# A change to a kernel

A Trainium2 kernel in Tile. Each change is traced through the code before it is run; then its result is given, and at the end why.

## The inputs

From the reference program:

~~~python
D_MODEL = 1024
BATCH = 1
SEQ = 256
DEPTH = 1
PLE_DIM = 256
D_CONF = D_MODEL // 2
D_SC = D_MODEL // 2
N_GROUPS_CONF = 8
N_GROUPS_SC = 8
CONF_KERNEL = 31
SC_KERNEL = 3
FFN_KERNEL = 3
D_FF = 2816
EPS = 1e-6
W_IN_COLS = 2 * D_CONF + 3 * D_SC + 2 * D_MODEL
HEAD_DIM = 64
SWA_Q_HEADS = 8
SWA_KV_HEADS = 2
SWA_GROUP = SWA_Q_HEADS // SWA_KV_HEADS
WINDOW = 128
DIFF_HEADS = 4
DIFF_V_DIM = 2 * HEAD_DIM
SWA_WIDTH = SWA_Q_HEADS * HEAD_DIM
DIFF_WIDTH = DIFF_HEADS * DIFF_V_DIM
MIX_WIDTH = SWA_WIDTH + DIFF_WIDTH
QA_COLS = SWA_Q_HEADS * HEAD_DIM
KA_COLS = SWA_KV_HEADS * HEAD_DIM
VA_COLS = SWA_KV_HEADS * HEAD_DIM
QB_COLS = DIFF_HEADS * 2 * HEAD_DIM
KB_COLS = DIFF_HEADS * 2 * HEAD_DIM
VB_COLS = DIFF_HEADS * DIFF_V_DIM
IN_COLS = QA_COLS + KA_COLS + VA_COLS + QB_COLS + KB_COLS + VB_COLS
Q_BLOCK = 128
D_FF_2 = 4 * D_MODEL
CONV_WIDTH = 3
_drawn_inputs = setup_inputs
def setup_inputs(seed=0):
    out = dict(first_inputs(seed))
    for name, value in second_inputs(seed + 1).items():
        if name != "x":
            out[name + "_2"] = value
    return out
def setup_inputs(seed=0):
    import zlib
    import numpy as np
    out = dict(_drawn_inputs(seed))
    spreads = {}
    factors = {'b_gate': 8.0,
     'ln_a_b': 4.768,
     'conv_f_b': 4.076,
     'g_ple': 5.335,
     'diff_lq1_2': 6.161,
     'diff_lk1_2': 5.218,
     'conv_b_2': 3.421,
     'diff_lq2_2': 64.0,
     'diff_lk2_2': 64.0}
    for name, (base, spread) in spreads.items():
        noise = np.random.default_rng([zlib.crc32(name.encode()), seed]).standard_normal(out[name].shape)
        drawn = base * np.exp(spread * noise) if base else spread * noise
        out[name] = __import__('jax').numpy.asarray(drawn.astype(out[name].dtype))
    for name, factor in factors.items():
        out[name] = (out[name] * factor).astype(out[name].dtype)
    return out
~~~

## The kernel

This version passes the check below. Parts that the changes do not touch are left out, as marked.

~~~python
import heapq
import math
from contextlib import ExitStack
import numpy as np
import concourse.bass as bass
import concourse.tile as tile
from concourse import mybir
from concourse._compat import with_exitstack
from concourse.masks import make_identity
F32 = mybir.dt.float32
F32R = mybir.dt.float32r
AF = mybir.ActivationFunctionType
ALU = mybir.AluOpType
AX = mybir.AxisListType
P = 128
T = 256
DM = 1024
# ... lines 18 to 20 left out
GROUP = 8
# ... lines 22 to 36 left out
def _order():
# ... lines 38 to 40 left out
    for c in range(0, 16, 2):
        o["gate", c] = _blocks("w_in", (20 + c,), r8) + _blocks("w_in", (21 + c,), r8)
    for c in range(4):
# ... lines 44 to 50 stand in the diff
                o[n, 0] = _blocks(n, range(4), r8)
                del o[n, 2]
    def ffn(up, down, n, lag, first, whole):
# ... lines 54 to 93 left out
GROUPS = _groups()
# ... lines 95 to 103 left out
VOFF = {}
_o = 0
for _n, _w in VECS:
    VOFF[_n] = _o
    _o += _w
NV = _o
def _dist():
# ... lines 111 to 113 left out
    prev = (q + P - k).astype(np.float32)
    prev_w = np.where(q + P - k < 128, prev, -NEG).astype(np.float32)
# ... lines 116 to 124 stand in the diff
        except StopIteration:
# ... lines 126 to 134 stand in the diff
            moved = False
            for i, (c, g) in enumerate(self.waiting):
                if c():
                    del self.waiting[i]
# ... lines 139 to 172 stand in the diff
        return f"{s}{uid[0]}"
    class Bank:
        def __init__(self):
            self.t = ps.tile([P, 512], F32, tag="ps", name=nm("ps"))
            self.open = False
        def __getitem__(self, k):
            return self.t[k]
        def half(self, i):
            return self.t[:, i * T : (i + 1) * T]
        def pair(self):
            return self.t.rearrange("p (a t) -> p a t", a=2)
        def first(self):
            r = not self.open
            self.open = True
            return r
    NC = 79
    def cf():
        return ap.tile([P, T], F32, tag="c", name=nm("cf"), bufs=NC)
    def cr():
        return ap.tile([P, T], F32R, tag="c", name=nm("cr"), bufs=NC)
    def pair():
        return ap.tile([P, 2, T], F32, tag="pair", name=nm("pair"), bufs=10)
    def small(n, tag="small", bufs=12):
        return ap.tile([P, n], F32, tag=tag, name=nm(tag), bufs=bufs)
    raw, split = {}, {}
    offs = [0]
# ... lines 199 to 233 stand in the diff
        i += n
        if i == len(GROUPS[g]):
            split.pop(g)
# ... lines 237 to 239 left out
    def mmul(o, lhsT, rhs, first, last, cost=None):
        TE.matmul(o, lhsT=lhsT, rhs=rhs, start=first, stop=last, skip_group_check=True)
    def run(key, dst, xs, lastk, hook=None):
        for n, b in enumerate(ORDER[key]):
            _, k, m = b
            if hook:
                hook(n, k)
            if xs[k] is None:
# ... lines 248 to 272 stand in the diff
    G.memset(ones, 1.0)
    ones512 = cpool.tile([P, P], F32, name="ones512")
    G.memset(ones512, 1.0 / 512)
    means = {}
    for d in (1024, 512, 128):
        m = cpool.tile([P, 1], F32, name=f"mean{d}")
        G.memset(m, 1.0 / d)
        means[d] = m
# ... lines 281 to 286 stand in the diff
    def split_scaled(src, scale_ap):
        hi, lo = cr(), cr()
        S.activation(hi, src, AF.Identity, scale=scale_ap)
        V.scalar_tensor_tensor(lo, src, scale_ap, hi.bitcast(F32), op0=ALU.mult, op1=ALU.subtract)
        return hi, lo
    def split_plain(src):
        hi, lo = cr(), cr()
        S.copy(hi, src)
# ... lines 295 to 308 stand in the diff
            t = cf()
            S.activation(t, src, AF.Square, **kw)
            self.add(t)
        def done(self):
            return self.left == 0
        def mean(self, q, d, col=0):
            for h in range(2):
                TE.matmul(
# ... lines 317 to 323 stand in the diff
        r = small(n)
        G.tensor_tensor(r, v, mh[:, :n], op=ALU.pow)
        return r
    def diag(r2):
        d = cf()
        for h in range(2):
            V.tensor_scalar(d[:, h * P : (h + 1) * P], ident, r2[:, h : h + 1], None, op0=ALU.mult)
# ... lines 331 to 349 stand in the diff
    def need(box):
        if box[0] is None:
            plan.until(lambda: box[0] is not None)
        return box[0]
    def bc2(r):
        return r.unsqueeze(1).to_broadcast([P, 2, T])
    def evac_pair(q, r):
        u = pair()
        V.tensor_tensor(u, q.pair(), bc2(r), op=ALU.mult)
        return u
    s1, r1 = Sum(8), [None]
    xs = [None] * 8
    def take_x(c):
        hi, lo = cr(), cr()
# ... lines 364 to 396 stand in the diff
            V.tensor_tensor(t, qs[c].half(1), r, op=ALU.mult)
            S.activation(t, t, AF.Sigmoid)
# ... lines 399 to 404 stand in the diff
            av.append(o)
        del sg
        for c in range(4):
# ... lines 408 to 414 stand in the diff
                V.scalar_tensor_tensor(
# ... lines 416 to 461 stand in the diff
        plan.spawn(sc_task(c, q, qb))
# ... lines 463 to 509 stand in the diff
            yp[j + i] = t
    for j in range(0, 8, 2):
# ... lines 512 to 527 stand in the diff
        plan.spawn(mix_task(j, q))
# ... lines 529 to 542 stand in the diff
    plan.spawn(res_task(0, qs[0], s2, h2, "g_ffn"))
    plan.spawn(res_task(2, qs[1], s2, h2, "g_ffn"))
    del qs
    for j in (4, 6):
        q = Bank()
        run(("w_o", j), {j: (q, 0), j + 1: (q, 1)}, mix, 7)
        plan.spawn(res_task(j, q, s2, h2, "g_ffn"))
    def ffn_first(up, first, n, h, evac, r):
        qs = [Bank() for _ in range(first)]
        dst = {}
        for j in range(first):
            dst[j], dst[n + j] = (qs[j], 0), (qs[j], 1)
        run((up, 0), dst, h, 7)
        need(r)
        for j in range(first):
# ... lines 558 to 573 stand in the diff
    for j in range(2, 22):
        q = Bank()
        run(("w_up", j), {j: (q, 0), 22 + j: (q, 1)}, h2, 7)
        plan.spawn(f1_task(j, q))
        if j >= LAG1:
            run(("w_down", j - LAG1), ddst, f, 21)
# ... lines 580 to 587 left out
    gfp = small(8, "gfp", 1)
    V.tensor_tensor(
        gfp, vt[:, VOFF["g_final"] : VOFF["g_final"] + 8],
        vt[:, VOFF["attn_pre_g_2"] : VOFF["attn_pre_g_2"] + 8], op=ALU.mult,
    )
# ... lines 593 to 614 stand in the diff
    qs = [Bank(), Bank()]
    run(("w_ple_gate", 0), {m: (qs[m // 2], m % 2) for m in range(4)}, h3, 7)
    need(r3)
    plan.spawn(ple_task(0, qs[0]))
    plan.spawn(ple_task(2, qs[1]))
    del qs
    for j in (4, 6):
        q = Bank()
        run(("w_ple_gate", j), {j: (q, 0), j + 1: (q, 1)}, h3, 7)
        plan.spawn(ple_task(j, q))
    rqp = pair()
    r45 = small(2, "r45", 1)
# ... lines 627 to 652 stand in the diff
        S.copy(t, q[:, T:])
        rx[0] = t
# ... lines 655 to 678 stand in the diff
    ee = small(2, "ee", 1)
    nlam = small(1, "nlam", 1)
# ... lines 681 to 700 stand in the diff
    plan.spawn(v_task(vq))
    del vq
# ... lines 703 to 713 stand in the diff
        V.tensor_reduce(m3, t.rearrange("p (a k) -> p a k", a=3), axis=AX.X, op=ALU.max)
        nm2 = small(2, "nm2", 8)
        V.tensor_tensor(m3[:, 1:2], m3[:, 1:2], m3[:, 2:3], op=ALU.max)
        if sink is not None:
# ... lines 718 to 738 stand in the diff
    q = Bank()
    run("qa", {0: (q, 0), 4: (q, 1)}, h4, 7)
    def o1(u):
        qa[0], ka[0] = u[:, 0, :], u[:, 1, :]
    plan.spawn(qk_evac(q, rqp, o1))
    q = Bank()
    run("qb", {1: (q, 0), 2: (q, 1)}, h4, 7)
    def o2(u):
        qa[1], qa[2] = u[:, 0, :], u[:, 1, :]
    plan.spawn(qk_evac(q, bc2(rqp[:, 0, :]), o2))
# ... lines 749 to 755 stand in the diff
    plan.spawn(qc_task(q))
    mix = [None] * 8
    pw = [[None] * 4, [None] * 4]
    def swa_head(g, c):
        h = g * 4 + c
        yield lambda: qa[c] is not None
        box = []
        plan.spawn(softmax_task(qa[c], ka[0], g * 64, 0, SLOPES[h], vec1("swa_sinks_2", h), box))
        yield lambda: len(box) > 0
        t, rs = box[0]
# ... lines 766 to 768 left out
        pw[g][c] = pn
    def swa_task():
# ... lines 771 to 830 stand in the diff
                V.scalar_tensor_tensor(
# ... lines 832 to 896 stand in the diff
        plan.spawn(diff_task(h, q))
        del q
    ob = [Bank() for _ in range(4)]
    odst = {m: (ob[m // 2], m % 2) for m in range(8)}
    for k in range(8):
        run(("w_out_2", k), odst, mix, 7)
    s7, r7 = Sum(8), [None]
# ... lines 904 to 908 left out
    for p in range(4):
        sq = ap.tile([P, 512], F32, tag="pT", name=nm("pT"), bufs=4)
# ... lines 911 to 917 left out
    for h in range(2):
        TE.matmul(q6[:, h : h + 1], lhsT=acc6[:, h * P : (h + 1) * P], rhs=means[DM], start=True, stop=True)
    for p in range(4):
        u = pair()
        for i in range(2):
# ... lines 923 to 929 stand in the diff
            for i in range(2):
                j = 2 * p + i
                t = cf()
                V.tensor_tensor(t, og[p][:, i, :], x[j], op=ALU.add)
# ... lines 934 to 949 stand in the diff
                S.copy(xt[b][p // 2][:, p % 2, :], z.half(b))
            del z
    plan.spawn(x5_task())
# ... lines 953 to 969 stand in the diff
    def run_down(k):
        if f[k] is None:
            plan.until(lambda: f[k] is not None)
# ... lines 973 to 979 stand in the diff
                cs = slice(i * 512, (i + 1) * 512)
# ... lines 981 to 990 stand in the diff
        run(("w_up_2", j), {j: (q, 0), 32 + j: (q, 1)}, h7, 7)
        plan.spawn(f2_task(j, q))
# ... lines 993 to 996 left out
    for tt in range(2):
        sm = small(2)
        for i in range(2):
            t = ap.tile([P, 512], F32, tag="pT", name=nm("pT"), bufs=4)
# ... lines 1001 to 1007 left out
        m = small(1)
        V.tensor_tensor(m, sm[:, :1], sm[:, 1:], op=ALU.add)
        V.tensor_scalar(m, m, 1.0 / DM, EPS, op0=ALU.mult, op1=ALU.add)
        r = small(1)
        G.tensor_tensor(r, m, mh[:, :1], op=ALU.pow)
# ... lines 1013 to 1019 stand in the diff
def _host(inputs):
    a = {k: np.asarray(v) for k, v in inputs.items()}
    mats = {k: a[k].reshape(a[k].shape[-2:]) for k in a if k.startswith("w_")}
    win2 = mats["w_in_2"]
    cols = QA_PERM + list(range(512, 2304))
# ... lines 1025 to 1034 left out
    vec = np.empty((P, NV), np.float32)
# ... lines 1036 to 1043 left out
    xT = np.ascontiguousarray(a["x"].reshape(T, 8, P).transpose(1, 2, 0))
    pT = np.ascontiguousarray(a["p"].reshape(T, 2, P).transpose(1, 2, 0))
    gpost = np.ascontiguousarray(np.broadcast_to(a["ffn_post_g_2"].reshape(1, DM), (P, DM)))
    return {"w": w, "xT": xT, "pT": pT, "vec": vec, "dist": _dist(), "gpost": gpost}
def kernel(**inputs):
# ... lines 1049 to 1052 left out
    args = [
# ... lines 1054 to 1062 left out
~~~

## The check

Each version is built for the chip and then run in the instruction-level simulator with its race detector on. The run must end, and the outputs must be finite and agree with the reference within bounds. A version can fail by a data race, a semaphore race, a deadlock, NaN or inf, wrong values, a read of memory that it has not written, or a refusal by the build. The simulator fills memory that was never written with NaN and refuses most reads of bytes that still belong to an earlier tile. Tile gives a tile its slot at its first write; tiles of one tag take their slots in the order in which the code first writes them, while other ready work may be reordered; a deadlock over slots is found when the kernel is built. The race detector takes semaphore waits and drains, with what follows from them, as order. Queue order serves between TensorE's matmuls and transposes, except in the row-tile case below; on another engine it does not order a compute instruction's write after an earlier compute instruction's read, whatever the distance. It also counts as data races, when nothing orders them, two engines on one PSUM bank and 32-partition quadrant, reads included; two matmuls from different row tiles of one tiling mode into one bank and quadrant; and two Pool instructions in which different Q7 cores both read or both write the same 16 partitions, the cores being counted from each operand's start partition. A wait on an engine's compute instruction covers its earlier compute instructions. Most reads of SBUF or PSUM bytes last written under another tensor's name are refused, padding included.

## Change 1, to the kernel above

~~~diff
--- before.py
+++ after.py
@@ -44,7 +44,7 @@
         o["sc", c] = (
             _blocks("w_in", (12 + c,), r8) + _blocks("w_in", (16 + c,), r8) + _blocks("w_in", (8 + c,), r8)
         )
-    for n, nk in (("w_b_out", 4), ("w_ple", 2), ("w_a_out", 4), ("w_o", 8)):
+    for n, nk in (("w_ple", 2), ("w_b_out", 4), ("w_a_out", 4), ("w_o", 8)):
         for j in range(0, 8, 2):
             o[n, j] = _blocks(n, (j,), range(nk)) + _blocks(n, (j + 1,), range(nk))
             if n == "w_o" and j == 2:
@@ -116,9 +116,34 @@
     return np.ascontiguousarray(
         np.stack([np.concatenate([diag, prev_w, diag], 1), np.concatenate([diag, prev, diag], 1)], 1)
     )
+ACT_SETS = (AF.Sigmoid, AF.Silu, AF.Gelu_apprx_tanh, AF.Exp)
+LOG = []
 class Plan:
     def __init__(self):
-        self.t, self.heap, self.waiting, self.n, self.busy = 0.0, [], [], 0, False
+        self.clock = dict.fromkeys(("pe", "dve", "act", "pool", "dma"), 0.0)
+        self.written, self.read = {}, {}
+        self.now, self.heap, self.waiting, self.fill, self.n, self.busy = 0.0, [], [], [], 0, False
+        self.table = None
+    def at(self, tiles):
+        return max([self.written.get(t.tensor.name, 0.0) for t in tiles], default=0.0)
+    def op(self, eng, cost, outs, ins):
+        names = [t.tensor.name for t in outs]
+        start = max(self.clock[eng], self.at(ins) + (0.08 if eng == "pe" else 0.0))
+        for n in names:
+            start = max(start, self.read.get(n, 0.0))
+            if eng != "pe":
+                start = max(start, self.written.get(n, 0.0))
+        end = start + cost
+        LOG.append((eng, names[0], start, end))
+        self.clock[eng] = end
+        lat = {"pe": 0.2, "dma": 1.9}.get(eng, 0.13)
+        for n in names:
+            self.written[n] = end + (lat if eng != "pe" else 0.2)
+        for t in ins:
+            self.read[t.tensor.name] = max(self.read.get(t.tensor.name, 0.0), end)
+        if eng == "pe":
+            self.now = max(self.now, end)
+        return end
     def spawn(self, gen):
         try:
             y = next(gen)
@@ -126,9 +151,12 @@
             return
         if callable(y):
             self.waiting.append((y, gen))
+        elif y == "fill":
+            self.fill.append(gen)
         else:
             self.n += 1
-            heapq.heappush(self.heap, (self.t + y, self.n, gen))
+            at = self.now + y if isinstance(y, (int, float)) else self.at(y) - 0.15
+            heapq.heappush(self.heap, (at, self.n, gen))
     def _ready(self):
         moved = True
         while moved:
@@ -139,34 +167,94 @@
                     self.spawn(g)
                     moved = True
                     break
-    def tick(self, cost):
-        self.t += cost
+    def work(self, until=0.0, free=False):
         if self.busy:
             return
         self.busy = True
         self._ready()
-        while self.heap and self.heap[0][0] <= self.t:
-            self.spawn(heapq.heappop(self.heap)[2])
+        while True:
+            if self.heap and self.heap[0][0] <= max(self.now, until):
+                at, _, g = heapq.heappop(self.heap)
+                self.now = max(self.now, at)
+                self.spawn(g)
+            elif self.fill and self.clock["dve"] < max(self.now, until) + 0.1:
+                self.now = max(self.now, min(until, self.clock["dve"]))
+                self.spawn(self.fill.pop(0))
+            else:
+                break
             self._ready()
         self.busy = False
     def until(self, cond):
         self.busy = True
         self._ready()
         while not cond():
-            at, _, g = heapq.heappop(self.heap)
-            self.t = max(self.t, at)
-            self.spawn(g)
+            if self.heap and not (self.fill and self.clock["dve"] < self.heap[0][0]):
+                at, _, g = heapq.heappop(self.heap)
+                self.now = max(self.now, at)
+                self.spawn(g)
+            else:
+                self.now = max(self.now, self.clock["dve"])
+                self.spawn(self.fill.pop(0))
             self._ready()
         self.busy = False
+class Engine:
+    def __init__(self, plan, name, eng):
+        self.plan, self.name, self.eng = plan, name, eng
+    def __getattr__(self, op):
+        f = getattr(self.eng, op)
+        def call(*args, **kw):
+            r = f(*args, **kw)
+            out = kw["out"] if "out" in kw else args[0]
+            outs = [out] + [kw[k] for k in ("accum_out",) if k in kw]
+            rest = list(args[0 if "out" in kw else 1 :]) + [kw[k] for k in kw if k not in ("out", "accum_out")]
+            ins = [a for a in rest if hasattr(a, "tensor")]
+            self.plan.op(self.name, self.cost(op, out, ins, args, kw), outs, ins)
+            return r
+        return call
+    def cost(self, op, out, ins, args, kw):
+        n = math.prod(out.shape[1:])
+        p = sum(1 for a in ins if math.prod(a.shape[1:]) == 1)
+        if self.name == "pe":
+            if op == "transpose":
+                return 0.107
+            if ins[0].tensor.dtype == F32R:
+                return 0.0025 + n / 2400
+            return 0.2 if n == 1 else n / 600
+        if self.name == "act":
+            c = 0.1 + 0.00083 * n + 0.095 * p + (0.1 if "accum_out" in kw else 0.0)
+            func = args[2] if op == "activation" else None
+            if func in ACT_SETS and func != self.plan.table:
+                self.plan.table = func
+                c += 1.28
+            return c
+        if self.name == "pool":
+            if kw.get("op") == ALU.pow:
+                return 0.07 + 0.28 * n
+            return 0.14 + 0.00213 * n
+        if self.name == "dma":
+            return 0.1 + 128 * 4 * n / 360e3
+        if op == "tensor_reduce":
+            n = math.prod(ins[0].shape[1:])
+        if op == "reciprocal":
+            return 0.07 + 0.0063 * n
+        if op == "tensor_scalar" and ins[0].tensor.name[:2] != "ps":
+            return 0.11 + 0.00053 * n
+        return 0.067 + 0.00105 * n + (0.06 if op == "scalar_tensor_tensor" else 0.0)
 @with_exitstack
 def block_kernel(ctx: ExitStack, tc: tile.TileContext, w, xT, pT, vec, dist, gpost, out):
     nc = tc.nc
-    V, S, G, TE = nc.vector, nc.scalar, nc.gpsimd, nc.tensor
+    plan = Plan()
+    V, S, G, TE, D = (
+        Engine(plan, n, e)
+        for n, e in (
+            ("dve", nc.vector), ("act", nc.scalar), ("pool", nc.gpsimd), ("pe", nc.tensor), ("dma", nc.sync)
+        )
+    )
     cpool = ctx.enter_context(tc.tile_pool(name="cpool", bufs=1))
     wpool = ctx.enter_context(tc.tile_pool(name="wpool", bufs=3))
     ap = ctx.enter_context(tc.tile_pool(name="ap", bufs=1))
     ps = ctx.enter_context(tc.tile_pool(name="ps", bufs=8, space=bass.MemoryType.PSUM))
-    plan = Plan()
+    ctx.enter_context(tc.manual_schedule())
     uid = [0]
     def nm(s):
         uid[0] += 1
@@ -199,35 +287,49 @@
     for g in GROUPS:
         offs.append(offs[-1] + len(g))
     nload, nsplit, pos = [0], [0], [0, 0]
-    LEAD = 4
-    pool_lo = [False]
+    LEAD, HL = 4, 6
+    pool_lo = [0]
+    def ring(tag, i, bufs, dtype):
+        t = wpool.tile([P, GROUP * P], dtype, tag=tag, name=f"{tag}{i}", bufs=bufs)
+        names[tag, i] = t.tensor.name
+        old = names.pop((tag, i - bufs), None)
+        plan.read[t.tensor.name] = plan.read.get(old, 0.0)
+        return t
+    names = {}
+    POOL_LO = 8
     def load_to(g):
         while nload[0] <= min(g, len(GROUPS) - 1):
             i = nload[0]
             n = len(GROUPS[i])
-            t = wpool.tile([P, GROUP * P], F32, tag="raw", name=f"raw{i}", bufs=4)
+            t = ring("raw", i, 4, F32)
             src = w[offs[i] * P * P : offs[i + 1] * P * P].rearrange("(p f) -> p f", p=P)
-            nc.sync.dma_start(out=t[:, : n * P], in_=src)
+            D.dma_start(out=t[:, : n * P], in_=src)
             raw[i] = t
             nload[0] += 1
+    def split_task(i):
+        n = len(GROUPS[i]) * P
+        t = raw.pop(i)
+        yield [t]
+        hi = ring("hi", i, HL, F32R)
+        S.copy(hi[:, :n], t[:, :n])
+        yield [hi]
+        lo = ring("lo", i, HL, F32R)
+        e = G if pool_lo[0] and i % 8 < pool_lo[0] else V
+        e.tensor_tensor(lo[:, :n], t[:, :n], hi[:, :n].bitcast(F32), op=ALU.subtract)
+        split[i] = (hi, lo)
+        if i >= 4:
+            load_to(i + 4)
     def split_to(g):
         while nsplit[0] <= min(g, len(GROUPS) - 1):
-            i = nsplit[0]
-            load_to(i)
-            n = len(GROUPS[i]) * P
-            t = raw.pop(i)
-            hi = wpool.tile([P, GROUP * P], F32R, tag="hi", name=f"hi{i}", bufs=6)
-            lo = wpool.tile([P, GROUP * P], F32R, tag="lo", name=f"lo{i}", bufs=6)
-            e = G if pool_lo[0] and i % 2 else V
-            S.copy(hi[:, :n], t[:, :n])
-            e.tensor_tensor(lo[:, :n], t[:, :n], hi[:, :n].bitcast(F32), op=ALU.subtract)
-            split[i] = (hi, lo)
+            load_to(nsplit[0])
+            plan.spawn(split_task(nsplit[0]))
             nsplit[0] += 1
     def block(b, n=1):
         g, i = pos
         if i == 0:
             split_to(g + LEAD)
-            load_to(g + LEAD + 4)
+            if g not in split:
+                plan.until(lambda: g in split)
         assert GROUPS[g][i] == b, (GROUPS[g][i], b)
         hi, lo = split[g]
         r = (hi[:, i * P : (i + n) * P], lo[:, i * P : (i + n) * P])
@@ -248,25 +350,20 @@
                 plan.until(lambda: xs[k] is not None)
             wh, wl = block(b)
             xh, xl = xs[k]
+            plan.work(plan.at((wh, wl, xh, xl)))
             bank, i = dst[m]
             o = bank.half(i)
             mmul(o, wh, xh, bank.first(), False)
             mmul(o, wh, xl, False, False)
             mmul(o, wl, xh, False, k == lastk)
-            plan.tick(0.3276)
     vt = cpool.tile([P, NV], F32, name="vt")
     gm = cpool.tile([P, 8], F32, name="gm")
     x = [cf() for _ in range(8)]
-    nc.scalar.dma_start(out=gm, in_=vec[:, VOFF["g_mix"] : VOFF["g_mix"] + 8])
-    nc.sync.dma_start(out=x[0], in_=xT[0])
+    D.dma_start(out=gm, in_=vec[:, VOFF["g_mix"] : VOFF["g_mix"] + 8])
+    D.dma_start(out=x[0], in_=xT[0])
     load_to(2)
-    nc.sync.dma_start(out=x[1], in_=xT[1])
+    D.dma_start(out=x[1], in_=xT[1])
     load_to(3)
-    for c in range(2, 8):
-        nc.sync.dma_start(out=x[c], in_=xT[c])
-        if c == 2:
-            load_to(4)
-    nc.sync.dma_start(out=vt, in_=vec)
     ident = cpool.tile([P, P], F32, name="ident")
     make_identity(nc, ident)
     ones = cpool.tile([P, P], F32, name="ones")
@@ -281,6 +378,8 @@
     mh = cpool.tile([P, 8], F32, name="mh")
     G.memset(mh, -0.5)
     dt = cpool.tile([P, 2, 3 * P], F32, name="dt")
+    def preload(func):
+        S.activation(small(1, "pre", 1), mh[:, :1], func)
     pt = [None, None]
     def vec1(name, i):
         return vt[:, VOFF[name] + i : VOFF[name] + i + 1]
@@ -295,14 +394,14 @@
         V.tensor_tensor(lo, src, hi.bitcast(F32), op=ALU.subtract)
         return hi, lo
     class Sum:
-        def __init__(self, n):
-            self.acc, self.left = None, n
+        def __init__(self, n, eng=None):
+            self.acc, self.left, self.eng = None, n, eng or G
         def add(self, t):
             if self.acc is None:
                 self.acc = t
             else:
                 n = cf()
-                G.tensor_tensor(n, self.acc, t, op=ALU.add)
+                self.eng.tensor_tensor(n, self.acc, t, op=ALU.add)
                 self.acc = n
             self.left -= 1
         def square(self, src, **kw):
@@ -317,7 +416,6 @@
                     q[:, col + h : col + h + 1], lhsT=self.acc[:, h * P : (h + 1) * P], rhs=means[d],
                     start=True, stop=True,
                 )
-            plan.tick(0.42)
     def rstd(src, n, add=None):
         v = small(n)
         V.tensor_scalar(v, src, EPS, None, op0=ALU.add)
@@ -331,19 +429,18 @@
         return d
     def spread_mm(q, d):
         TE.matmul(q, lhsT=ones, rhs=d, start=True, stop=True)
-        plan.tick(0.45)
-    def norm_task(s, d, box, lag=1.6):
+    def norm_task(s, d, box):
         yield s.done
-        yield lag
+        yield [s.acc]
         q = Bank()
         s.mean(q, d)
-        yield 0.3
+        yield [q.t]
         r = rstd(q[:, :2], 2)
-        yield 1.0
+        yield [r]
         dg = diag(r)
-        yield 0.6
+        yield [dg]
         spread_mm(q[:, T:], dg)
-        yield 0.6
+        yield [q.t]
         o = cf()
         S.copy(o, q[:, T:])
         box[0] = o
@@ -364,33 +461,63 @@
         S.activation(hi, x[c], AF.Identity, scale=gm[:, c : c + 1])
         V.scalar_tensor_tensor(lo, x[c], gm[:, c : c + 1], hi.bitcast(F32), op0=ALU.mult, op1=ALU.subtract)
         xs[c] = (hi, lo)
-    plan.spawn(norm_task(s1, DM, r1, 1.0))
+        s1.square(x[c])
+    plan.spawn(norm_task(s1, DM, r1))
     xn = [None] * 8
     def xn_task():
         yield lambda: r1[0] is not None
-        for c in range(8):
-            t = cf()
-            V.scalar_tensor_tensor(t, x[c], gm[:, c : c + 1], r1[0], op0=ALU.mult, op1=ALU.mult)
-            xn[c] = split_plain(t)
-            yield 0.7
+        yield [r1[0]]
+        ts, hs = [], []
+        for c in range(9):
+            if c < 8:
+                t = cf()
+                V.scalar_tensor_tensor(t, x[c], gm[:, c : c + 1], r1[0], op0=ALU.mult, op1=ALU.mult)
+                hi = cr()
+                S.copy(hi, t)
+                ts.append(t)
+                hs.append(hi)
+            if c > 0:
+                lo = cr()
+                V.tensor_tensor(lo, ts[c - 1], hs[c - 1].bitcast(F32), op=ALU.subtract)
+                xn[c - 1] = hs[c - 1], lo
+            yield 0.4
     plan.spawn(xn_task())
+    preload(AF.Sigmoid)
     take_x(0)
+    for g, cs in ((0, (2,)), (1, (3,)), (2, (4, 5)), (3, (6, 7))):
+        split_to(g)
+        plan.until(lambda: g in split)
+        for c in cs:
+            D.dma_start(out=x[c], in_=xT[c])
+        if g == 1:
+            take_x(1)
+        load_to(g + 4)
+    D.dma_start(out=vt, in_=vec)
     qs = [Bank() for _ in range(4)]
     def hook_a(n, k):
-        if n % 8 == 2 and k < 7:
-            take_x(k + 1)
-        if n % 8 == 6:
-            s1.square(x[k])
+        if n % 8 in (2, 6):
+            c = 2 * k + 2 + (n % 8 == 6)
+            if c < 8:
+                take_x(c)
     dst = {}
     for c in range(4):
         dst[c], dst[4 + c] = (qs[c], 0), (qs[c], 1)
     run("a", dst, xs, 7, hook_a)
-    nc.sync.dma_start(out=dt, in_=dist)
+    D.dma_start(out=dt, in_=dist)
+    for c in range(2):
+        t = cf()
+        D.dma_start(out=t, in_=pT[c])
+        pt[c] = t
+    def pt_task():
+        yield 40.0
+        for c in range(2):
+            pt[c] = split_plain(pt[c])
+    plan.spawn(pt_task())
     acc = [None] * 4
     lastconv = [False]
     def conv_task():
-        yield 0.2
         r = need(r1)
+        yield [qs[0].t]
         sg = []
         for c in range(4):
             t = cf()
@@ -399,6 +526,7 @@
             sg.append(t)
         av = []
         for c in range(4):
+            yield [sg[c]]
             V.tensor_tensor(sg[c], sg[c], r, op=ALU.mult)
             o = qs[c // 2].half(c % 2)
             V.tensor_tensor(o, qs[c].half(0), sg[c], op=ALU.mult)
@@ -408,7 +536,7 @@
             t = cf()
             S.activation(t, av[c], AF.Identity, scale=vec1("conv_a_w", 30 * 4 + c), bias=vec1("conv_a_b", c))
             acc[c] = t
-        yield 0.5
+        yield [acc[0]]
         for k in range(29, -1, -1):
             s = 30 - k
             for c in range(4):
@@ -416,46 +544,56 @@
                     acc[c][:, s:], av[c][:, : T - s], vec1("conv_a_w", k * 4 + c), acc[c][:, s:],
                     op0=ALU.mult, op1=ALU.add,
                 )
-                yield CONV_DT
+                yield "fill"
         lastconv[0] = True
-    CONV_DT = 0.56
-    pool_lo[0] = True
+        pool_lo[0] = 0
+    pool_lo[0] = POOL_LO
     plan.spawn(conv_task())
     gates = [None] * 16
     def gate_task(c, q):
-        yield 0.2
+        yield [q.t]
+        if c < 4:
+            u = evac_pair(q, need(r1))
+            yield [u]
         for i in range(2):
             g = cf()
-            S.activation(g, q.half(i), AF.Sigmoid, bias=vec1("b_gate", c + i))
+            S.activation(g, u[:, i, :] if c < 4 else q.half(i), AF.Sigmoid, bias=vec1("b_gate", c + i))
             gates[c + i] = g
     for c in range(0, 16, 2):
         q = Bank()
-        run(("gate", c), {20 + c: (q, 0), 21 + c: (q, 1)}, xn, 7)
+        run(("gate", c), {20 + c: (q, 0), 21 + c: (q, 1)}, xs if c < 4 else xn, 7)
         plan.spawn(gate_task(c, q))
-    def conv3(src, wn, n, j, bn):
+    def conv3_first(src, wn, n, j, bn):
         t = cf()
         if bn is None:
             S.activation(t, src, AF.Identity, scale=vec1(wn, 2 * n + j))
         else:
             S.activation(t, src, AF.Identity, scale=vec1(wn, 2 * n + j), bias=vec1(bn, j))
+        return t
+    def conv3_rest(t, src, wn, n, j):
         for k in (1, 0):
             s = 2 - k
             V.scalar_tensor_tensor(
                 t[:, s:], src[:, : T - s], vec1(wn, k * n + j), t[:, s:], op0=ALU.mult, op1=ALU.add
             )
-        return t
     shl = [None] * 4
     def sc_task(c, q, qb):
-        yield 0.2
+        yield [q.t]
         m = cf()
         S.copy(m, q.half(1))
-        yield 0.4
+        yield [m]
         V.tensor_tensor(m, q.half(0), m, op=ALU.mult)
-        yield 0.4
-        t = conv3(m, "conv_b_w", 4, c, None)
+        yield [m]
+        t = conv3_first(m, "conv_b_w", 4, c, None)
+        yield [t, qb.t]
+        conv3_rest(t, m, "conv_b_w", 4, c)
         V.tensor_tensor(t, qb.half(0), t, op=ALU.mult)
-        yield 0.4
-        shl[c] = split_plain(t)
+        yield [t]
+        hi, lo = cr(), cr()
+        S.copy(hi, t)
+        yield [hi]
+        V.tensor_tensor(lo, t, hi.bitcast(F32), op=ALU.subtract)
+        shl[c] = hi, lo
     for c in range(4):
         q, qb = Bank(), Bank()
         run(("sc", c), {12 + c: (q, 0), 16 + c: (q, 1), 8 + c: (qb, 0)}, xn, 7)
@@ -463,47 +601,44 @@
     ahl = [None] * 4
     def ln_task():
         yield lambda: lastconv[0]
-        s = Sum(4)
+        s = Sum(4, V)
         for c in range(4):
             s.add(acc[c])
-        yield 1.8
+        yield [s.acc]
         q = Bank()
         TE.matmul(q[:, :T], lhsT=ones512, rhs=s.acc, start=True, stop=True)
-        plan.tick(0.44)
-        yield 0.6
-        sv = Sum(4)
+        yield [q.t]
+        sv = Sum(4, V)
+        ts = []
         for c in range(4):
             V.tensor_tensor(acc[c], acc[c], q[:, :T], op=ALU.subtract)
-            sv.square(acc[c])
+            t = cf()
+            S.activation(t, acc[c], AF.Square)
+            ts.append(t)
+        for t in ts:
+            sv.add(t)
+        preload(AF.Silu)
         rl = [None]
-        plan.spawn(norm_task(sv, 512, rl, 1.5))
+        plan.spawn(norm_task(sv, 512, rl))
         yield lambda: rl[0] is not None
-        yield 0.2
+        yield [rl[0]]
         for c in range(4):
             V.tensor_tensor(acc[c], acc[c], rl[0], op=ALU.mult)
             S.activation(acc[c], acc[c], AF.Silu, scale=vec1("ln_a_g", c), bias=vec1("ln_a_b", c))
-        yield 0.4
         for c in range(4):
+            yield [acc[c]]
             ahl[c] = split_plain(acc[c])
     plan.spawn(ln_task())
     yb = [None] * 8
     def yb_task(j, q):
-        yield 0.2
+        yield [q.t]
         for i in range(2):
             t = cf()
             V.tensor_tensor(t, q.half(i), gates[8 + j + i], op=ALU.mult)
             yb[j + i] = t
-    for j in range(0, 8, 2):
-        q = Bank()
-        run(("w_b_out", j), {j: (q, 0), j + 1: (q, 1)}, shl, 3)
-        plan.spawn(yb_task(j, q))
-    for c in range(2):
-        t = cf()
-        nc.sync.dma_start(out=t, in_=pT[c])
-        pt[c] = split_plain(t)
     yp = [None] * 8
     def yp_task(j, q):
-        yield 0.2
+        yield [q.t]
         for i in range(2):
             t = cf()
             S.copy(t, q.half(i))
@@ -512,16 +647,18 @@
         q = Bank()
         run(("w_ple", j), {j: (q, 0), j + 1: (q, 1)}, pt, 1)
         plan.spawn(yp_task(j, q))
-    pool_lo[0] = False
+    for j in range(0, 8, 2):
+        q = Bank()
+        run(("w_b_out", j), {j: (q, 0), j + 1: (q, 1)}, shl, 3)
+        plan.spawn(yb_task(j, q))
     mix = [None] * 8
     def mix_task(j, q):
-        yield 0.2
+        yield [q.t]
         for i in range(2):
             t = cf()
             V.tensor_tensor(t, q.half(i), gates[j + i], op=ALU.mult)
             V.tensor_tensor(t, t, yb[j + i], op=ALU.add)
             mix[j + i] = split_plain(t)
-            yield 0.3
     for j in range(0, 8, 2):
         q = Bank()
         run(("w_a_out", j), {j: (q, 0), j + 1: (q, 1)}, ahl, 3)
@@ -529,14 +666,23 @@
     s2, r2 = Sum(8), [None]
     h2 = [None] * 8
     def res_task(j, q, s, h, g):
-        yield 0.2
+        yield [q.t]
+        hs = []
         for i in range(2):
             t = cf()
             V.tensor_tensor(t, q.half(i), x[j + i], op=ALU.add)
             x[j + i] = t
-            h[j + i] = split_scaled(t, vec1(g, j + i))
-            s.square(t)
-            yield 0.1
+            hi = cr()
+            S.activation(hi, t, AF.Identity, scale=vec1(g, j + i))
+            hs.append(hi)
+        for i in range(2):
+            yield [hs[i]]
+            lo = cr()
+            V.scalar_tensor_tensor(
+                lo, x[j + i], vec1(g, j + i), hs[i].bitcast(F32), op0=ALU.mult, op1=ALU.subtract
+            )
+            h[j + i] = hs[i], lo
+            s.square(x[j + i])
     plan.spawn(norm_task(s2, DM, r2))
     qs = [Bank(), Bank()]
     run(("w_o", 0), {m: (qs[m // 2], m % 2) for m in range(4)}, mix, 7)
@@ -558,16 +704,22 @@
             plan.spawn(evac(j, qs[j]))
     f = [None] * 22
     def f1_task(j, q):
-        yield 0.2
+        yield [q.t]
         u = evac_pair(q, r2[0])
-        yield 0.5
-        c = conv3(u[:, 0, :], "conv_f_w", 22, j, "conv_f_b")
-        yield 0.7
+        yield [u]
+        c = conv3_first(u[:, 0, :], "conv_f_w", 22, j, "conv_f_b")
+        yield [c]
+        conv3_rest(c, u[:, 0, :], "conv_f_w", 22, j)
+        yield [c]
         S.activation(c, c, AF.Gelu_apprx_tanh)
-        yield 0.5
+        yield [c]
         V.tensor_tensor(c, c, u[:, 1, :], op=ALU.mult)
-        yield 0.3
-        f[j] = split_plain(c)
+        yield [c]
+        hi, lo = cr(), cr()
+        S.copy(hi, c)
+        yield [hi]
+        V.tensor_tensor(lo, c, hi.bitcast(F32), op=ALU.subtract)
+        f[j] = hi, lo
     ffn_first("w_up", 2, 22, h2, f1_task, r2)
     down = [Bank() for _ in range(4)]
     ddst = {m: (down[m // 2], m % 2) for m in range(8)}
@@ -593,22 +745,31 @@
     s4, s5 = Sum(8), Sum(8)
     h4 = [None] * 8
     def ple_task(j, q):
-        yield 0.2
+        yield [q.t]
         u = evac_pair(q, r3[0])
-        yield 0.4
+        yield [u]
         ts = []
         for i in range(2):
             t = cf()
             S.activation(t, u[:, i, :], AF.Sigmoid)
             ts.append(t)
-        yield 0.4
+        hs = []
         for i in range(2):
             t = ts[i]
+            yield [t]
             V.tensor_tensor(t, t, yp[j + i], op=ALU.mult)
             V.tensor_tensor(t, t, x[j + i], op=ALU.add)
             x[j + i] = t
-            h4[j + i] = split_scaled(t, gfp[:, j + i : j + i + 1])
-            yield 0.2
+            hi = cr()
+            S.activation(hi, t, AF.Identity, scale=gfp[:, j + i : j + i + 1])
+            hs.append(hi)
+        for i in range(2):
+            yield [hs[i]]
+            lo = cr()
+            V.scalar_tensor_tensor(
+                lo, ts[i], gfp[:, j + i : j + i + 1], hs[i].bitcast(F32), op0=ALU.mult, op1=ALU.subtract
+            )
+            h4[j + i] = hs[i], lo
         for i in range(2):
             s4.square(ts[i])
             s5.square(ts[i], scale=vec1("g_final", j + i))
@@ -627,26 +788,27 @@
     rx, rdone = [None], [False]
     def r45_task():
         yield lambda: s4.done() and s5.done()
-        yield 2.0
+        yield [s4.acc, s5.acc]
         q = Bank()
         s4.mean(q, DM, 0)
         s5.mean(q, DM, 2)
-        yield 0.3
+        yield [q.t]
         r4 = rstd(q[:, :2], 2)
-        yield 0.8
+        yield [r4]
         t = small(2)
         V.tensor_tensor(t, q[:, 2:4], r4, op=ALU.mult)
         V.tensor_tensor(t, t, r4, op=ALU.mult)
         r5 = rstd(t, 2)
         dx = diag(r4)
-        yield 0.8
+        yield [dx]
+        spread_mm(q[:, T:], dx)
+        yield [r5]
         V.tensor_tensor(r45, r4, r5, op=ALU.mult)
         dq = diag(r45)
-        yield 0.5
-        spread_mm(q[:, T:], dx)
+        yield [dq]
         q2 = Bank()
         spread_mm(q2[:, :T], dq)
-        yield 0.6
+        yield [q2.t]
         S.activation(rqp[:, 0, :], q2[:, :T], AF.Identity, scale=0.125)
         S.copy(rqp[:, 1, :], q2[:, :T])
         t = cf()
@@ -655,24 +817,25 @@
         rdone[0] = True
         yield 4.0
         for j in range(8):
+            yield "fill"
             t = cf()
             V.scalar_tensor_tensor(t, x[j], vec1("g_final", j), rx[0], op0=ALU.mult, op1=ALU.mult)
             x[j] = t
-            yield 1.0
     plan.spawn(r45_task())
     vq = [[Bank(), Bank()] for _ in range(2)]
     for k in range(8):
         if h4[k] is None:
             plan.until(lambda: h4[k] is not None)
         wh, wl = block(ORDER["v", k][0], 5)
+        plan.work(plan.at((wh, wl) + h4[k]))
         for tt in range(2):
+            plan.work()
             xh, xl = (z[:, tt * P : (tt + 1) * P] for z in h4[k])
             for i, (a, b) in enumerate(((0, 256), (256, 640))):
                 o = vq[tt][i][:, : b - a]
                 mmul(o, xh, wh[:, a:b], k == 0, False)
                 mmul(o, xh, wl[:, a:b], False, False)
                 mmul(o, xl, wh[:, a:b], False, k == 7)
-            plan.tick(0.81)
     vv = []
     for tt in range(2):
         vv.append(cpool.tile([P, 640], F32, name=f"vv{tt}"))
@@ -681,20 +844,19 @@
     gsub = small(1, "gsub", 1)
     def v_task(vq):
         yield lambda: rdone[0]
+        yield [vq[1][1].t, r45]
         for tt in range(2):
             t = vv[tt]
             S.activation(t[:, :256], vq[tt][0][:, :256], AF.Identity, scale=r45[:, tt : tt + 1])
             S.activation(t[:, 256:], vq[tt][1][:, :384], AF.Identity, scale=r45[:, tt : tt + 1])
-        yield 0.1
         for i in range(2):
             t = small(64, "lqk", 2)
             a = VOFF[f"diff_lq{i + 1}_2"]
             b = VOFF[f"diff_lk{i + 1}_2"]
             V.tensor_tensor(t, vt[:, a : a + 64], vt[:, b : b + 64], op=ALU.mult)
             V.tensor_reduce(ee[:, i : i + 1], t, axis=AX.X, op=ALU.add)
-        yield 0.1
         S.activation(ee, ee, AF.Exp)
-        yield 0.4
+        yield [ee]
         V.tensor_tensor(nlam, ee[:, 1:2], ee[:, 0:1], op=ALU.subtract)
         V.tensor_scalar(nlam, nlam, -LAMBDA_INIT, None, op0=ALU.add)
         V.tensor_scalar(gsub, vec1("diff_subln_g_2", 0), 1.0 - LAMBDA_INIT, None, op0=ALU.mult)
@@ -703,11 +865,11 @@
     def sc_tile(tag, bufs):
         return ap.tile([P, 3 * P], F32, tag=tag, name=nm(tag), bufs=bufs)
     def softmax_task(qt, kt, p0, d, slope, sink, box):
+        yield [qt, kt]
         z = Bank()
         TE.matmul(z[:, :P], lhsT=qt[p0 : p0 + 64, :P], rhs=kt[p0 : p0 + 64, :P], start=True, stop=True)
         TE.matmul(z[:, P : 3 * P], lhsT=qt[p0 : p0 + 64, P:], rhs=kt[p0 : p0 + 64, :], start=True, stop=True)
-        plan.tick(0.64)
-        yield 0.4
+        yield [z.t]
         t = sc_tile("sc", 6)
         V.scalar_tensor_tensor(t, dt[:, d, :], -slope, z[:, : 3 * P], op0=ALU.mult, op1=ALU.add)
         m3 = small(3, "m3", 8)
@@ -718,21 +880,23 @@
             V.tensor_scalar(nm2, m3[:, :2], sink, -1.0, op0=ALU.max, op1=ALU.mult)
         else:
             V.tensor_scalar(nm2, m3[:, :2], -1.0, None, op0=ALU.mult)
-        yield 1.0
+        yield [nm2]
         sums = small(2, "sums", 8)
         S.activation(t[:, :P], t[:, :P], AF.Exp, bias=nm2[:, 0:1], accum_out=sums[:, 0:1])
         S.activation(t[:, P:], t[:, P:], AF.Exp, bias=nm2[:, 1:2], accum_out=sums[:, 1:2])
         if sink is not None:
             es = small(2, "es", 8)
             S.activation(es, nm2, AF.Exp, bias=sink)
-        yield 1.0
-        if sink is not None:
+            yield [es]
             V.tensor_tensor(sums, sums, es, op=ALU.add)
+        else:
+            yield [sums]
         V.reciprocal(sums, sums)
         box.append((t, sums))
     qa, ka = [None] * 4, [None]
     def qk_evac(q, r, out_):
         yield lambda: rdone[0]
+        yield [q.t, rqp]
         u = pair()
         V.tensor_tensor(u, q.pair(), r, op=ALU.mult)
         out_(u)
@@ -749,7 +913,7 @@
     q = Bank()
     run("qc", {3: (q, 0)}, h4, 7)
     def qc_task(q):
-        yield 0.1
+        yield [q.t]
         t = cf()
         V.tensor_tensor(t, q.half(0), rqp[:, 0, :], op=ALU.mult)
         qa[3] = t
@@ -771,60 +935,55 @@
         heads = [(g, c) for g in range(2) for c in range(4)]
         for g, c in heads:
             plan.spawn(swa_head(g, c))
-            yield 2.0
+            yield SWA_DT
         yield lambda: all(p is not None for r in pw for p in r)
         yo = [Bank(), Bank()]
         for g in range(2):
             pts = []
             for b in range(3):
+                yield pw[g]
                 z = Bank()
                 for c in range(4):
                     TE.transpose(z[:, c * P : (c + 1) * P], pw[g][c][:, b * P : (b + 1) * P], ident)
-                plan.tick(0.44)
-                yield 0.3
                 t = ap.tile([P, 512], F32, tag="pT", name=nm("pT"), bufs=4)
                 S.copy(t, z.t)
                 pts.append(t)
                 del z
-                yield 0.3
             for c in range(4):
                 pw[g][c] = None
             va0 = vv[0][:, g * 64 : (g + 1) * 64]
             va1 = vv[1][:, g * 64 : (g + 1) * 64]
             o0 = yo[0][g * 64 : (g + 1) * 64, :]
             o1 = yo[1][g * 64 : (g + 1) * 64, :]
+            yield [pts[0]]
             TE.matmul(o0, lhsT=va0, rhs=pts[0], start=True, stop=True)
-            plan.tick(0.86)
-            yield 0.1
+            yield [pts[1]]
             TE.matmul(o1, lhsT=va0, rhs=pts[1], start=True, stop=False)
-            plan.tick(0.86)
-            yield 0.1
+            yield [pts[2]]
             TE.matmul(o1, lhsT=va1, rhs=pts[2], start=False, stop=True)
-            plan.tick(0.86)
-            yield 0.1
         red = cf()
         for b in range(2):
+            yield [yo[b].t]
             sq = ap.tile([P, 512], F32, tag="pT", name=nm("pT"), bufs=4)
             S.activation(sq, yo[b].t, AF.Square)
-            yield 0.5
+            yield [sq]
             V.tensor_reduce(
                 red[:, b * P : (b + 1) * P], sq.rearrange("p (c t) -> p t c", c=4), axis=AX.X, op=ALU.add
             )
-        yield 0.8
+        yield [red]
         q = Bank()
         for b in range(2):
             TE.matmul(q[:, b : b + 1], lhsT=red[:, b * P : (b + 1) * P], rhs=means[512], start=True, stop=True)
-        plan.tick(0.42)
-        yield 0.3
+        yield [q.t]
         r = rstd(q[:, :2], 2)
-        yield 1.0
+        yield [r]
         d = diag(r)
-        yield 0.5
+        yield [d]
         spread_mm(q[:, T:], d)
-        yield 0.5
+        yield [q.t]
         rsw = cf()
         S.copy(rsw, q[:, T:])
-        yield 0.5
+        yield [rsw]
         for c in range(4):
             t = cf()
             for b in range(2):
@@ -832,65 +991,71 @@
                     t[:, b * P : (b + 1) * P], yo[b][:, c * P : (c + 1) * P], vec1("swa_out_g_2", c),
                     rsw[:, b * P : (b + 1) * P], op0=ALU.mult, op1=ALU.mult,
                 )
-            mix[c] = split_plain(t)
-            yield 0.5
+            yield [t]
+            hi, lo = cr(), cr()
+            S.copy(hi, t)
+            yield [hi]
+            V.tensor_tensor(lo, t, hi.bitcast(F32), op=ALU.subtract)
+            mix[c] = hi, lo
+    SWA_DT = 2.0
     plan.spawn(swa_task())
     def diff_task(h, q):
-        yield 0.1
+        yield [q.t]
         u = pair()
         V.tensor_tensor(u, q.pair(), rqp, op=ALU.mult)
         del q
-        yield 0.8
         maps = []
         for m in range(2):
             plan.spawn(softmax_task(u[:, 0, :], u[:, 1, :], m * 64, 1, SLOPES[8 + h], None, maps))
-            yield 1.2
+            yield 1.0
         yield lambda: len(maps) == 2
         (t0, r0_), (t1, r1_) = maps
         V.tensor_scalar(r1_, r1_, nlam, None, op0=ALU.mult)
         for b, sl in ((0, slice(0, P)), (1, slice(P, 3 * P))):
             V.tensor_scalar(t0[:, sl], t0[:, sl], r0_[:, b : b + 1], None, op0=ALU.mult)
             V.scalar_tensor_tensor(t0[:, sl], t1[:, sl], r1_[:, b : b + 1], t0[:, sl], op0=ALU.mult, op1=ALU.add)
-        yield 1.2
+        yield [t0]
         z = Bank()
         for b in range(3):
             TE.transpose(z[:, b * P : (b + 1) * P], t0[:, b * P : (b + 1) * P], ident)
-        plan.tick(0.33)
-        yield 0.3
+        yield [z.t]
         pd = sc_tile("pn", 8)
         S.copy(pd, z[:, : 3 * P])
         del z
-        yield 0.6
+        yield [pd]
         o = Bank()
         c0 = 128 + h * P
         TE.matmul(o[:, :T], lhsT=vv[0][:, c0 : c0 + P], rhs=pd[:, :T], start=True, stop=False)
         TE.matmul(o[:, P:T], lhsT=vv[1][:, c0 : c0 + P], rhs=pd[:, T:], start=False, stop=True)
-        plan.tick(0.64)
-        yield 0.3
+        yield [o.t]
         y = cf()
         S.copy(y, o[:, :T])
-        yield 0.4
+        yield [y]
         sq = cf()
         V.tensor_tensor(sq, o[:, :T], y, op=ALU.mult)
         V.tensor_scalar(sq, sq, 3.4e38, None, op0=ALU.min)
         del o
-        yield 0.6
+        yield [sq]
         q = Bank()
         for b in range(2):
             TE.matmul(q[:, b : b + 1], lhsT=sq[:, b * P : (b + 1) * P], rhs=means[128], start=True, stop=True)
-        plan.tick(0.42)
-        yield 0.3
+        yield [q.t]
         fin = small(2)
+        r = rstd(q[:, :2], 2)
         V.tensor_scalar(fin, q[:, :2], 2.65e36, None, op0=ALU.is_lt)
-        r = rstd(q[:, :2], 2)
-        yield 0.9
+        yield [r]
         V.tensor_tensor(r, r, fin, op=ALU.mult)
         d = diag(r)
-        yield 0.5
+        yield [d]
         spread_mm(q[:, T:], d)
-        yield 0.4
+        yield [q.t]
         V.scalar_tensor_tensor(y, y, gsub, q[:, T:], op0=ALU.mult, op1=ALU.mult)
-        mix[4 + h] = split_plain(y)
+        yield [y]
+        hi, lo = cr(), cr()
+        S.copy(hi, y)
+        yield [hi]
+        V.tensor_tensor(lo, y, hi.bitcast(F32), op=ALU.subtract)
+        mix[4 + h] = hi, lo
     for h in range(4):
         q = Bank()
         run(("qk", h), {6 + h: (q, 0), 10 + h: (q, 1)}, h4, 7)
@@ -923,7 +1088,7 @@
             S.activation(u[:, i, :], ob[p].half(i), AF.Identity, scale=vec1("attn_post_g_2", 2 * p + i))
         og.append(u)
     spread_mm(q6[:, T:], diag(rstd(q6[:, :2], 2)))
-    plan.spawn(norm_task(s7, DM, r7, 3.0))
+    plan.spawn(norm_task(s7, DM, r7))
     def x5_task():
         for p in range(4):
             V.tensor_tensor(og[p], og[p], bc2(q6[:, T:]), op=ALU.mult)
@@ -934,16 +1099,17 @@
                 x[j] = t
                 h7[j] = split_scaled(t, vec1("ffn_pre_g_2", j))
                 s7.square(t)
-                yield 0.8
+                if j:
+                    yield 0.3
     def xt_task():
         for p in range(4):
             yield lambda: h7[2 * p + 1] is not None
+            yield [x[2 * p + 1]]
             z = Bank()
             for i in range(2):
                 for b in range(2):
                     TE.transpose(z[:, b * T + i * P : b * T + (i + 1) * P], x[2 * p + i][:, b * P : (b + 1) * P], ident)
-            plan.tick(0.44)
-            yield 1.0
+            yield [z.t]
             for b in range(2):
                 if xt[b][p // 2] is None:
                     xt[b][p // 2] = pair()
@@ -953,17 +1119,24 @@
     del ob, odst
     f = [None] * 32
     def f2_task(j, q):
-        yield 0.2
+        yield [q.t]
         u = evac_pair(q, r7[0])
-        yield 0.5
-        c = conv3(u[:, 0, :], "conv_w_2", 64, j, "conv_b_2")
-        d = conv3(u[:, 1, :], "conv_w_2", 64, 32 + j, "conv_b_2")
-        yield 0.6
+        yield [u]
+        c = conv3_first(u[:, 0, :], "conv_w_2", 64, j, "conv_b_2")
+        d = conv3_first(u[:, 1, :], "conv_w_2", 64, 32 + j, "conv_b_2")
+        yield [c]
+        conv3_rest(c, u[:, 0, :], "conv_w_2", 64, j)
         S.activation(c, c, AF.Gelu_apprx_tanh)
-        yield 0.6
+        yield [d]
+        conv3_rest(d, u[:, 1, :], "conv_w_2", 64, 32 + j)
+        yield [c]
         V.tensor_tensor(c, c, d, op=ALU.mult)
-        yield 0.3
-        f[j] = split_plain(c)
+        yield [c]
+        hi, lo = cr(), cr()
+        S.copy(hi, c)
+        yield [hi]
+        V.tensor_tensor(lo, c, hi.bitcast(F32), op=ALU.subtract)
+        f[j] = hi, lo
     ffn_first("w_up_2", 4, 32, h7, f2_task, r7)
     plan.spawn(xt_task())
     down = [[Bank() for _ in range(2)] for _ in range(2)]
@@ -973,7 +1146,9 @@
         wh, wl = block(ORDER["w_down_2", k][0], 8)
         fh, fl = f[k]
         f[k] = ()
+        plan.work(plan.at((wh, wl, fh, fl)))
         for tt in range(2):
+            plan.work()
             a, b = (z[:, tt * P : (tt + 1) * P] for z in (fh, fl))
             for i in range(2):
                 o = down[tt][i].t
@@ -981,10 +1156,9 @@
                 mmul(o, a, wh[:, cs], k == 0, False)
                 mmul(o, a, wl[:, cs], False, False)
                 mmul(o, b, wh[:, cs], False, k == 31)
-                plan.tick(0.648)
     for i in range(2):
         t = pair().rearrange("p a t -> p (a t)")
-        nc.sync.dma_start(out=t, in_=gpost[:, i * 512 : (i + 1) * 512])
+        D.dma_start(out=t, in_=gpost[:, i * 512 : (i + 1) * 512])
         gp.append(t)
     for j in range(4, 32):
         q = Bank()
@@ -1013,7 +1187,7 @@
         for i in range(2):
             t = ap.tile([P, 512], F32, tag="pT", name=nm("pT"), bufs=4)
             V.scalar_tensor_tensor(t, ogs[i], r, xt[tt][i].rearrange("p a t -> p (a t)"), op0=ALU.mult, op1=ALU.add)
-            nc.sync.dma_start(out=out[tt * P : (tt + 1) * P, i * 512 : (i + 1) * 512], in_=t)
+            D.dma_start(out=out[tt * P : (tt + 1) * P, i * 512 : (i + 1) * 512], in_=t)
 def _feat(a):
     a = np.asarray(a, np.float32).reshape(-1, P)
     return a.T
~~~

### Trace

1. The diff in order:
 - `_order`: `w_ple` goes ahead of `w_b_out`.
 - `Plan`: `tick` gives way to modelled clocks, `work`, a `fill` list and `at`. A new `Engine` wraps each engine.
 - Kernel head: `plan` is built first, and `manual_schedule` is entered.
 - Weights: `ring`, `split_task`, `HL = 6`, and a pool share of 8 in 8 (tags raw 4, hi 6, lo 6).
 - Start: the x DMAs are interleaved with the first four splits, `vt` comes later, and there is a `preload` (tag pre, 1 buffer).
 - `Sum` takes an engine. `norm_task` yields on tiles.
 - `take_x` squares as well. `xn_task` is staggered. `hook_a` takes two x per k. `pt_task` is new.
 - `conv_task` yields `"fill"`. Gates c < 4 use `xs`. `conv3` is split in two.
 - sc, ln, yb, yp, mix, res, f1, ple, r45, v, softmax, swa, diff, xt and f2 get tile yields, and some splits are written out.

2. Do the start loads reach every x before it is used? The queue gets gm, x0, raw0 to raw2, x1, raw3, and then the loop. g=0 issues x2 and raw4, g=1 issues x3, `take_x(1)` and raw5, g=2 issues x4, x5 and raw6, and g=3 issues x6, x7 and raw7. `hook_a` gives c=2,3 at k=0, c=4,5 at k=1 and c=6,7 at k=2; at k=3, c=8 is refused by `c < 8`. All eight are taken once, `xs[1]` exists before k=1, and `s1` counts down from 8 to 0. This closes on `take_x(1)` and the loop.

3. Can a raw load be issued ahead of the reads of its slot's previous tile? raw4 takes raw0's slot. `plan.until(lambda: g in split)` stands before `load_to(g + 4)`, and split 0 is set only after the copy and the subtract, so raw0's readers are traced. In the middle, block(4) calls `split_to(8)` and so `load_to(8)`, which needs the readers of raw4 traced. `split_task(4)` was spawned at block(0). Three matmuls of 256 columns cost 3 × 0.109 = 0.33, so four full groups take about 10.5 µs. In the model raw4 is visible before block(4) is reached, while the PE starts after raw3 is visible, near 9, and reaches block(4) near 20. `work` in each block pops it, and its own `load_to(i + 4)` fires first. In steady state a raw DMA costs 1.56 per 2.6 µs of PE. A late split would make this order bad, but the printed costs leave several microseconds.

4. hi and lo have six slots. At block(g), split g+4 is spawned and reuses the slot of g-2, whose last matmul was traced before block(g-1). The last group is bounded by `min(g, len(GROUPS) - 1)`. Tasks stay in order because the DMA and ACT clocks are monotone. This closes.

5. Does the wrapper meet every call? `out` is taken from kw or `args[0]`, and inputs are whatever has `tensor`. A matmul's first input is `lhsT`, whose dtype is looked up. `activation` takes the function as `args[2]`, and all printed calls pass it there. `make_identity` uses the raw `nc`. `eng or G` tests the object's truth, which `__getattr__` on an instance does not intercept. `preload` reads `mh`, memset earlier, and its output is read by no one.

6. Is `pt` a tile when `run` expects a pair? `xs[k] is None` would not catch a raw tile. `pt_task` is delayed by 40. Before `w_ple` come 128 gate blocks (42 µs) and 96 sc blocks (31 µs), 73 µs in all, and both splits are then done. The delay closes it by 30 µs.

7. Gates with c < 4 multiply unnormalised `xs` = x·gm. The factor r1 is per token, along the free dim. `evac_pair(q, need(r1))` applies it before the sigmoid, and bias follows in the activation, so the values equal the `xn` form. `u` exists only for c < 4 and is evaluated only there. xs 16, xn 16, x 8, acc 4, pt 2, r1 and early gates come to about 55 of 79.

8. Conv: in `conv_task`, `av` goes to banks qs[0] and qs[1]. For c=1 the output is bank 0's upper half, whose gate value the sigmoid loop has already read. All four sigmoids are issued before the first product, so the added yields do not break this. `qs` is rebound only at `w_o`, long after. `lastconv` is set after 30 × 4 steps, and a wait for `ahl` reaches `until`, which pops `fill`.

9. PSUM: conv holds 2 banks, sc uses 2 plus 2 pending, and a norm takes 1 at most, giving 7. In the v phase there are 4 for `vq` and 2 in `r45_task`. qa and qb make 8, and qc would be a ninth if r45 were unfinished. The last s5 add comes a few µs after the ple tasks, while the v matmuls take 8 × 1.6 = 13 µs, so r45 ends first by the model.

10. Can the `x[j]` rescale be skipped before `x5_task`? The eight steps are now `"fill"`. They run whenever the DVE clock falls under the present, in both `work` and `until`. Attention spans tens of µs, with DVE waiting on ACT and PE in each diff tail, and `w_out_2` waits for every `mix`. Eight steps should fit; no printed line forces them.

11. Softmax: tag sc has 6 buffers. A swa head starts every 2 µs and its tile lives about 3 to 5 µs, which gives 2 or 3. Diff maps add 2, perhaps 3. The total is close to six when DVE lags, and the yields now follow modelled times. The count cannot be completed from the print; no line shows a seventh. sums, nm2 and m3 have 8 each. `small` has 12; each diff holds `fin` and `r`, 8 at four heads, plus a swa one.

12. Row tiles: K=64 score matmuls at p0 0 and 64 each write their own `z`, and both matmuls into one `z` share p0. In `yo` the two g use different output partitions with K=128. The Trainium skill's PSUM page makes row tiles in one bank the hazard, and none share one. In `r45_task`, `spread_mm(q[:, T:], dx)` with start clears only bits, and `q[:, 2:4]` was read for `t` beforehand.

13. Written-out splits: f1, f2, sc, swa and diff each write hi by `S.copy`, then lo by a V subtract, and only then publish the pair, so a reader finds both. In `f2_task`, `conv3_rest(d…)` precedes `c*d`. In `xt_task` the x tiles are those after x5, since `h7[2p+1]` is set after `x[j] = t`. The `_groups` lines are left out, and `block` asserts the order.

14. No certain fault was found. The riskiest places are slot counts fixed by trace order, sc with 6 and raw with 4. The raw one is closed by `until` and the modelled lead; the sc one rests on the estimate of step 11. A slot deadlock at build is the main residual, then a late fill giving wrong values. The forecast is a pass.

Verdict before the run: it passes the check (chance of passing: 70 in 100).

### Result

The version passed the check.

## Why change 1 passed

A near version deadlocked:

~~~text
DeadlockException: Deadlock detected!
Tile raw4_117 (needed by I-118, InstDMACopy from kernel.py::206) is waiting for a slot of tag 'raw' of pool 'wpool' (bufs=4); all of that tag's slots are held by raw0_81, raw1_83, raw2_85, raw3_88.
If the tiles on a line above must be live at the same time, raise bufs= for their tag or give some of them another tag.
  line 1230, in kernel: with tile.TileContext(nc) as tc:
~~~

From that version to this one:

~~~diff
--- before.py
+++ after.py
@@ -318,4 +318,6 @@
         e.tensor_tensor(lo[:, :n], t[:, :n], hi[:, :n].bitcast(F32), op=ALU.subtract)
         split[i] = (hi, lo)
+        if i >= 4:
+            load_to(i + 4)
     def split_to(g):
         while nsplit[0] <= min(g, len(GROUPS) - 1):
@@ -329,5 +331,4 @@
             if g not in split:
                 plan.until(lambda: g in split)
-            load_to(g + LEAD + 4)
         assert GROUPS[g][i] == b, (GROUPS[g][i], b)
         hi, lo = split[g]
@@ -486,4 +487,5 @@
     for g, cs in ((0, (2,)), (1, (3,)), (2, (4, 5)), (3, (6, 7))):
         split_to(g)
+        plan.until(lambda: g in split)
         for c in cs:
             D.dma_start(out=x[c], in_=xT[c])
~~~

The weak place is the `raw` ring of four slots once splitting is spawned. `split_task` pops its tile and stops at `yield [t]`, so its readers, the `S.copy` and the subtract, are traced later. `manual_schedule` is entered, and the message fits trace order being kept.

In the near version the start loop ran `split_to(0)`, which only queued the task, and then `load_to(4)`. raw4's DMA therefore stood ahead of the reads that free raw0. The message says this: raw4_117 waits while raw0_81 to raw3_88 hold the slots. It does not name the calling line. That loop is the first printed call to ask for more than raw3.

Here `plan.until(lambda: g in split)` forces both readers of raw g to be traced before `load_to(g + 4)`. The near version's `load_to(g + LEAD + 4)` in `block` had the same shape: it followed the spawn of split g+4 and asked for that split's slot (not run alone). Now `load_to(i + 4)` stands after the subtract in `split_task`. The deciding rule, that under a fixed schedule a load must not be traced before the reads that free its slot when those reads stand behind work queued after the load, fits the message and the check's slot rule.

On a chip. No chip run of this version is shown, and a pass in the simulator leaves that open.

The trace in hindsight. The forecast was right. Step 3 decided it: it named the `until` before `load_to(g + 4)` and `split_task`'s own load. One part of it is false: "the PE starts after raw3 is visible, near 9, and reaches block(4) near 20". In `op` the PE start depends on its own clock and inputs; raw0 is visible near 2.9, its hi near 4.2, so the PE starts near 4.3 and, with 16 blocks in the first four groups, reaches block(4) near 11. raw4 is visible near 8.3, so the lead is about 3 µs and the closure stands. Steps 9, 10 and 11 rested on estimates of banks, fill progress and `sc` slots; the pass settles them for this build. Step 13 leaned on the left-out `_groups`.

To carry over. When a slot's readers move into a deferred task under a fixed schedule, check that each reload of that slot is traced after those readers, at the start loop as well as in steady state.
